# A change to a kernel

A Trainium2 kernel in raw Bass. Each change is traced through the code before it is run; then its result is given, and at the end why.

## The inputs

From the reference program:

~~~python
D_MODEL = 1024
BATCH = 1
SEQ = 256
DEPTH = 2
HEAD_DIM = 64
N_HEADS_TOTAL = D_MODEL // HEAD_DIM
N_HEADS_A = N_HEADS_TOTAL // 4
N_HEADS_B = N_HEADS_TOTAL // 4
N_HEADS_C = N_HEADS_TOTAL // 2
N_KV_C = N_HEADS_C // 4
N_IDX_HEADS = 4
IDX_DIM = HEAD_DIM
TOPK_MAX = 256
WINDOW = 128
BLOCK = 128
ROPE_THETA = 10000.0
NORM_EPS = 1e-6
MIX_WIDTH = N_HEADS_TOTAL * HEAD_DIM
D_FF = -(-8 * D_MODEL // (3 * 256)) * 256
_COLS = (N_HEADS_A * HEAD_DIM, HEAD_DIM, HEAD_DIM,
         N_IDX_HEADS * IDX_DIM, IDX_DIM, N_IDX_HEADS,
         N_HEADS_B * HEAD_DIM, N_HEADS_B * HEAD_DIM, N_HEADS_B * HEAD_DIM,
         N_HEADS_C * HEAD_DIM, N_KV_C * HEAD_DIM, N_KV_C * HEAD_DIM)
IN_COLS = sum(_COLS)
CTX_LEN = 256
GRID_W = 64
EPS = 1e-6
A_HEADS = 4
A_QK = 128
A_V = 256
A_WIDTH = A_HEADS * A_V
A_CHUNK = 64
F_BIAS_LO = 3.0
F_BIAS_HI = 6.0
B_HEADS = 8
B_QK = 64
B_V = 128
B_WIDTH = B_HEADS * B_V
B_QBLOCK = 128
ROPE_AXIS_DIM = B_QK // 2
C_GROUPS = 4
N_BRANCH = 3
def setup_inputs(seed=0):
    out = dict(first_inputs(seed))
    for name, value in second_inputs(seed + 1).items():
        if name != "x":
            out[name + "_2"] = value
    return out
def setup_inputs(seed=0):
    import zlib
    import numpy as np
    out = dict(_drawn_inputs(seed))
    spreads = {}
    factors = {'ln1': 3.11,
     'ln2': 6.24,
     'qn_a': 8.0,
     'kn_a': 8.0,
     'qn_c': 8.0,
     'kn_c': 8.0,
     'sinks': 8.0,
     'g_out': 5.735,
     'norm_w_2': 8.0,
     'b_ada_2': 3.649,
     'a_norm_w_2': 8.0,
     'q_norm_w_2': 8.0,
     'k_norm_w_2': 8.0,
     'lambda_q1_2': 8.0,
     'lambda_k1_2': 8.0,
     'lambda_q2_2': 6.339,
     'lambda_k2_2': 8.0,
     'subln_w_2': 8.0}
    for name, (base, spread) in spreads.items():
        noise = np.random.default_rng([zlib.crc32(name.encode()), seed]).standard_normal(out[name].shape)
        drawn = base * np.exp(spread * noise) if base else spread * noise
        out[name] = jnp.asarray(drawn.astype(out[name].dtype))
    for name, factor in factors.items():
        out[name] = (out[name] * factor).astype(out[name].dtype)
    return out
~~~

## The kernel

This version passes the check below. Parts that the changes do not touch are left out, as marked.

~~~python
import numpy as np
import concourse.bass as bass
from concourse import mybir
from contextlib import ExitStack
P = 128
T = 256
D = 1024
KC = D // P
DEPTH = 2
D_FF = 2816
FC = D_FF // P
BEGUN = 1
# ... lines 13 to 18 left out
V_UNITS, QK_UNITS, WO_UNITS, FF_UNITS, DOWN_UNITS = 4, 16, KC, 2 * FC, 3 * KC
FIRST_UNITS = V_UNITS + QK_UNITS + WO_UNITS + FF_UNITS + DOWN_UNITS
# ... lines 21 to 27 left out
LAYER_GROUPS = MOD1 * P // GROUP
FIRST_GROUPS = DEPTH * LAYER_GROUPS
GROUPS = FIRST_GROUPS + DEPTH * MOD2 * P // GROUP
STEPS = GROUPS * KC
LEAD = KC
BESIDE = LAYER_GROUPS
LAYER_STEPS = (2 + BESIDE) * KC, 3 * KC
BESIDE_HALVES = 2 * BESIDE * KC
BESIDE_FIRST = 2 * (LEAD + 2 * KC)
IN_UNITS = V_UNITS + QK_UNITS
# ... lines 38 to 44 left out
SOFT = SCORED[2:]
TILES = [("c0", 0), ("b", 0), ("c0", 1), ("b", 1), ("c1", 0), ("c1", 1), ("a", 0), ("a", 1)]
PARITY = {"c0": 0, "b": 1, "c1": 0, "a": 1}
QK_STEPS, TURN_STEPS = 8, 8
BEGINNING = (2, 3)
NORM_STEPS, WAITING_STEPS = 2, 3
# ... lines 51 to 56 stand in the diff
def _places(sizes):
    at, out = 0, {}
    for name, n in sizes:
        out[name] = at
        at += n
    return out, at
CONST, COMMON_W = _places([("ident", P), ("ones", P), ("heads", P)])
# ... lines 64 to 73 left out
def constants():
# ... lines 75 to 80 left out
    put("ident", np.eye(P, dtype=f))
# ... lines 82 to 105 left out
    put("causal", np.where(s <= q, 0, -BIG).astype(f).reshape(P, 2 * T))
    put("strict", np.where(s < q, 0, -BIG).astype(f).reshape(P, 2 * T))
    put("band", np.where((s <= q) & (q - s < 128), 0, -BIG).astype(f).reshape(P, 2 * T))
# ... lines 109 to 112 left out
    rows, more = angle(even), angle(odd)
    zero = np.ones((P, 1))
    tables = [np.cos(rows), zero, np.sin(rows[:, 1:]), np.cos(more), np.sin(more)]
# ... lines 116 to 120 left out
def build(nc, stream, mods, consts, consts2, par1, par2, lam, ccols, xT, ctxT, outT):
# ... lines 122 to 140 left out
    CA = sb("CA", [P, 3, KC])
# ... lines 142 to 144 left out
    M2 = sb("M2", [P, DEPTH, MOD2, 2])
    A2 = sb("A2", [P, DEPTH, KC, 2])
    COL = sb("COL", [P, 64])
# ... lines 148 to 154 left out
    OC = P1[:, :, :].rearrange("p a b -> p (a b)")[:, 0:16 * KC].rearrange("p (i a b) -> p i a b", i=4, a=KC)
# ... lines 156 to 160 left out
    ident, ones, heads = const("ident"), const("ones"), const("heads")
# ... lines 162 to 165 left out
    def work(at, *shape, of=WORK):
        n = int(np.prod(shape))
        v = of[:, at:at + n]
        names = "abcd"[:len(shape)]
        if len(shape) > 1:
            v = v.rearrange(f"p ({' '.join(names)}) -> p {' '.join(names)}",
                            **{names[i]: shape[i] for i in range(len(shape))})
        return v
# ... lines 174 to 181 left out
    RO, SN = work(11520, 2, 2, T), work(12544, 2, 2, T)
    WK = work(14336, 2, T)
    SQO = [work(at, T) for at in (14848, 14848 + T, 0, T)]
    PRX = [XX[:, 4 * n:4 * n + 4, 0:T] for n in range(2)]
    GATE = work(15360, 4, T)
# ... lines 187 to 193 stand in the diff
    CW = work(21504, KC, STRIP)
    RS = work(20480, 2, T)
    SQ = work(7168, KC, T)
    NX = work(9216, KC, T)
    STK = work(15360, 4, T)
# ... lines 199 to 205 left out
    YB = work(0, KC, 2 * T)
    KB = work(4096, KC, 2 * T)
    V2 = work(8192, 4, D)
# ... lines 209 to 237 left out
    PS = ctx.enter_context(nc.psum_tensor("PS", [P, 8, 512], f32))
# ... lines 239 to 245 left out
    mod_full = [sem(f"mod_full{i}") for i in range(4)]
    raw_far = [sem(f"lead_full_then_raw_far{h}") for h in range(4)]
    lead_full = raw_far + [sem(f"lead_full{h}") for h in range(8, 2 * LEAD)]
# ... lines 249 to 258 left out
    sticks, c_spread = sem("sticks"), sem("c_spread")
    mod_read = sem("mod_read")
# ... lines 261 to 280 left out
    c_copied, acc_done, ahi, a_done = (sem(n) for n in ("c_copied", "acc_done", "ahi", "a_done"))
# ... lines 282 to 293 left out
        def wait(self):
            self.eng.wait_ge(self.s, self.n)
# ... lines 296 to 317 left out
    def order(group):
        return group if group < LAYER_GROUPS else group - BESIDE
    def by_head(x):
        return x.rearrange("p (a b) -> p b a", a=2)
    def looped(eng, base, count, step, body):
        with eng.Fori(0, count // step) as i:
            for j in range(step):
                body(i, j)
    def stages(l):
        at, out = DEPTH * FIRST_UNITS + l * SECOND_UNITS, {}
# ... lines 328 to 361 left out
    def pieces(f, l):
        parts, last = unit_cuts(l), 8 * per_head(l) - 1
        if f < 0:
            return [(0, p) for p in range(len(parts))]
        begun = {1 + (x - 1) * last // 7: x for x in range(1, 8)}
        return [(begun[f - p], p) for p in range(len(parts)) if f - p in begun]
    def ended(f, l):
        return [x for x, p in pieces(f, l) if p == len(unit_cuts(l)) - 1]
    def ended_since(f, steps, l):
        return ended(f - steps, l) if f >= steps else []
# ... lines 372 to 378 left out
    def cells(d, l):
        return {x: n for n, x in enumerate((c, a) for c in range(4) for y, z in cover(d, c, l) for a in range(y, z))}
# ... lines 381 to 394 left out
    def second_pe(pe, feature_unit, token_pair, units_begun):
        def layer(l):
# ... lines 397 to 407 left out
            def filler():
                for half in range(2):
                    pe.wait_ge(lo_done[half], st["ag"] + 2)
                pe.matmul(PS[:, (st["ag"] + 1) % 4, 0:P], ident, ident, start=True, stop=True).then_inc(unit_done, 1)
# ... lines 412 to 423 left out
            for at, rows in ((0, GI), (32, TG)):
                for d in range(2):
                    for c in range(4):
                        to = at + (4 * d + c) * 4
                        last = pe.transpose(PS[:, 7, to:to + 4], rows[0:4, d, c * P:(c + 1) * P], ident[0:4, 0:4])
# ... lines 429 to 435 left out
            def spread(e):
                if e:
                    pe.wait_ge(nms, 8 * l + e)
                pe.matmul(PS[:, 6, t0:], PICK[0:64, e // 2:e // 2 + 1].broadcast_to([64, P]), CMX[0:64, e % 2, t0:],
# ... lines 440 to 451 left out
            def numerator(e, first):
# ... lines 453 to 457 left out
                elif past:
                    pe.wait_ge(post_done, past)
                for a in range(first, first + 2):
                    bank = pair_bank(e, first, l) + a - first
                    from_ = [c for c in range(4) if (c, a) in at]
                    for i, c in enumerate(from_):
# ... lines 464 to 565 left out
            steps, per = tiles(l), per_head(l)
            def score(f):
# ... lines 568 to 571 left out
                for m in range(2):
                    rows = slice(64 * m, 64 * m + 64)
# ... lines 574 to 693 left out
    def second_act(act, done, next_high, high_half, exponentials, sigmoids, gate_functions, inverse_root, chain, root, squared):
        def layer(l):
# ... lines 696 to 707 left out
            def copied(b, dst, lo, scale=1.0):
                def body(i, j):
                    done(b, i, j)
                    bank = (b + j) % 4
                    act.activation(dst[:, bass.ds(4 * i + j, 1), lo:], PS[:, bank:bank + 1, 0:2 * T - lo],
                                   ACT.Copy).then_inc(bank_read[bank], 1)
                    next_high(b, i, j)
                return body
            def values(b):
                def body(j):
                    done(b, 0, j)
                    bank, row = (b + j) % 4, j % 2 * 2
                    act.activation(V2[:, row:row + 2, (j // 2 * 2) * P:(j // 2 * 2 + 2) * P],
                                   PS[:, bank, :].rearrange("p (b c) -> p b c", b=2),
                                   ACT.Copy).then_inc(bank_read[bank], 1)
                    next_high(b, 0, j)
                return body
            def halves(b):
                def body(j):
                    done(b, 0, j)
                    bank = (b + j) % 4
                    if l == 0:
                        act.activation(FOLD[:, j % 4, :], PS[:, bank, T:2 * T], ACT.Copy).then_inc(f_copied, 1)
                    elif j % 2:
                        act.activation(FOLD[:, j % 4, :], PS[:, bank, 0:T], ACT.Copy).then_inc(bank_read[bank], 1)
# ... lines 733 to 753 left out
            for x in range(8):
# ... lines 755 to 759 left out
                if x == 7:
                    act.wait_ge(gdve, l + 1)
                    act.activation(CMX[0:4, :, :], CM[0:4, :, :], ACT.Copy).then_inc(cm_hi, 1)
                    act.activation(TG[0:4, :, :], TG[0:4, :, :], ACT.Exp, scale=-1.0).then_inc(gexp, 1)
            b = st["av"]
            for x in range(8):
                done(b, 0, x)
                row = x % 2 * 2
                act.activation(VH[:, row:row + 2, x // 2, 0:T], PS[:, (b + x) % 4, :].rearrange("p (b c) -> p b c", b=2),
                               ACT.Copy).then_inc(v_hi, 1)
# ... lines 770 to 772 left out
            def spread_copy(e):
# ... lines 774 to 777 left out
                act.activation(NMS[:, e % 2, t0:], PS[:, 6, t0:], ACT.Copy).then_inc(nms, 1)
# ... lines 779 to 793 left out
            def high(e):
                d, cut = e % 2, slice(0, len(cells(e % 2, l)))
                act.wait_ge(weighted, 8 * l + e + 1)
                act.activation(EBH[:, d, cut, :], EBF[:, d, cut, :], ACT.Copy).then_inc(ehi, 1)
# ... lines 798 to 834 left out
            for k in range(KC):
                act.wait_ge(gated, 24 * l + k + 1 + BEGUN)
                act.activation(Y2[:, 0, k, t0:], G[:, k, t0:], ACT.Copy).then_inc(yhi, 1)
            def z_gate(name, branch):
                b = st[name]
                def body(i, j):
# ... lines 841 to 846 left out
                    act.activation(Y2[:, 0, bass.ds(4 * i + j, 1), t0:], YB[:, bass.ds(4 * i + j, 1), t0:],
                                   ACT.Copy).then_inc(yhi, 1)
# ... lines 849 to 901 left out
            steps, tb, per = tiles(l), tile_base(l), per_head(l)
# ... lines 903 to 914 left out
            def head_out(h):
                act.wait_ge(pv2, tb + (h + 1) * per)
                act.activation(YB[:, h, t0:], PS[:, 6 + h % 2, t0:], ACT.Copy).then_inc(ob2, 1)
# ... lines 918 to 929 left out
            for f in range(len(steps)):
# ... lines 931 to 934 left out
                act.activation(WT[:, f % 2, 0:blocks, :],
                               PS[:, 4, 0:blocks * P].rearrange("p (a b) -> p a b", a=blocks),
                               ACT.Copy).then_inc(wt2, 1)
# ... lines 938 to 958 left out
            for x in range(4):
                take(2 * x)
                take(2 * x + 1)
                if x in (1, 2):
                    for k in range(4 * x - 4, 4 * x):
                        act.wait_ge(gated, 24 * l + 8 + k + 1 + BEGUN)
                        act.activation(Y2[:, 0, k, t0:], YB[:, k, t0:], ACT.Copy).then_inc(yhi, 1)
            merge("bmerge", 1)
            items, past, copied = fourier_items(l)
            for i in range(len(items)):
                act.wait_ge(f1, past + i + 1)
                act.activation(FOLD[:, i % 4, :], PS[:, 4 + i % 4, T:2 * T], ACT.Copy).then_inc(f_copied, 1)
            for i in range(len(items)):
# ... lines 972 to 975 left out
                act.activation(SINES[:, i % 4, :, 1:P], sines, ACT.Copy).then_inc(f_copied, 1)
            z_gate("cz", 2)
            def acc_high(k):
                act.wait_ge(acc_done, (2 * l + 1) * KC + k + 1 + BEGUN)
                act.activation(H2[:, 0, k, t0:], ACC[:, k, t0:], ACT.Copy).then_inc(ahi, 1)
# ... lines 981 to 995 left out
    def second_dve(dve, done, next_low, refine, chain, refined, squares_added):
        def layer(l):
# ... lines 998 to 1098 left out
            def post(e, first):
# ... lines 1100 to 1109 left out
                if d == 0:
                    dve.tensor_tensor(HT[:, h, first:first + 2, :], sums[:, :, 0:T],
                                      r[:, :, None].broadcast_to([P, 2, T]), ALU.mult).then_inc(post_done, 1)
# ... lines 1113 to 1169 left out
            def lows(name, count=8):
                b = st[name]
                looped(dve, b, count, 4, lambda i, j: next_low(b, i, j))
            def z_gate(name, branch):
# ... lines 1174 to 1187 left out
                looped(dve, b, 8, 4, body)
            def merge(name, branch, last=None):
# ... lines 1190 to 1208 left out
                if last is None:
                    looped(dve, b, 16, 4, body)
                    return
                looped(dve, b, 12, 4, body)
# ... lines 1213 to 1254 left out
            steps, tb, per = tiles(l), tile_base(l), per_head(l)
            def top(f):
                h, q = steps[f]
# ... lines 1258 to 1263 left out
            def combine(f):
                h, q = steps[f]
# ... lines 1266 to 1297 left out
            def scale_head(h):
                o = YB[:, h, t0:].rearrange("p (a b) -> p a b", b=P)
                dve.tensor_tensor(o, o, OC[:, 2, h, 2 * l:][:, :, None].broadcast_to([P, per, P]),
# ... lines 1301 to 1303 left out
            for f in range(len(steps)):
                combine(f)
                if f + 2 < len(steps):
# ... lines 1307 to 1313 left out
            for f in range(len(steps), len(steps) + per + 3):
# ... lines 1315 to 1317 left out
            sums, total_of, spread, var = (OC[:, i, :, 2 * l:] for i in (1, 0, 2, 3))
            chain(dve.scalar_tensor_tensor(spread, total_of, EPS, total_of, ALU.mult, ALU.mult))
            chain.wait()
            dve.scalar_tensor_tensor(var, sums, 1.0 / P, spread, ALU.mult, ALU.add).then_inc(var2, 1)
# ... lines 1322 to 1346 left out
            for i, (p, y) in enumerate(items):
# ... lines 1348 to 1350 left out
                for o, op in enumerate((ALU.add, ALU.subtract)):
# ... lines 1352 to 1356 left out
            for i, (p, y) in enumerate(items):
                dve.wait_ge(f_copied, copied + len(items) + i + 1)
                bank = PS[:, 4 + i % 4, :].rearrange("p (o t) -> p o t", o=2)
                rows = YB[:, 2 * y:2 * y + 2, p * T:(p + 1) * T]
                cosines, sines = (x.rearrange("p o (a b) -> p o a b", a=2)
                                  for x in (bank[:, :, 0:P], SINES[:, i % 4, :, :]))
                after = rows[:, :, P:T].rearrange("p o (b a) -> p o a b", a=2)
                until = rows[:, :, 1:P + 1][:, :, ::-1].rearrange("p o (b a) -> p o a b", a=2)
                chain(dve.tensor_tensor(after, cosines, sines, ALU.add))
                dve.tensor_copy(rows[:, :, 0:1], bank[:, :, P:P + 1])
# ... lines 1367 to 1376 left out
            def residual(i, j, squares=False):
# ... lines 1378 to 1381 left out
                for p in parts(l):
                    x = XX[:, bass.ds(4 * i + j, 1), p * T:(p + 1) * T]
                    ins = dve.scalar_tensor_tensor(x, PS[:, bank:bank + 1, p * T - t0:(p + 1) * T - t0],
                                                   M2[:, l, bass.ds(4 * i + (16 + j), 1), 1 - p], x, ALU.mult, ALU.add)
# ... lines 1386 to 1398 left out
    def finish(sp):
        for k in range(KC):
            u = stages(DEPTH - 1)["out"] + k
            sp.wait_ge(bank_read[u % 4], earlier(u) + 1)
        sp.dma_start(outT, X).then_inc(out_done, 16)
        sp.wait_ge(out_done, 16)
    @block.sync
    def _(sp):
        def modulation(s):
            for half in range(2):
                modulation_half(2 * s + half)
        def modulation_half(h):
            half = mods[h // 2, :, 2 * (h % 2):2 * (h % 2) + 2, :]
            beside = h - BESIDE_FIRST
            if 2 * LEAD <= h and beside < 4:
# ... lines 1414 to 1419 stand in the diff
                sp.dma_start(LEADING[h], half).then_inc(lead_full[h - 4], 16)
            else:
                sp.dma_start(GRING[:, h % 4, :, :], half).then_inc(mod_full[h % 4], 16)
        def unit(v, i=0):
            for half in range(2):
                g = 2 * v + half
                if g >= 4:
                    behind = 3 if WIDE_FROM + 2 <= v < WIDE_END + 2 else 1
                    sp.wait_ge(lo_done[half], 4 * i + (v - behind))
                cut = slice(half * KC // 2, (half + 1) * KC // 2)
                sp.dma_start(raw(v, half), stream[4 * i + v, :, cut, :]).then_inc(raw_signal(v, half), 16)
        def units(first, end):
            with sp.Fori(0, (end - first) // 4) as i:
                for j in range(4):
                    unit(first + j, i)
        def halves_behind(l, v):
            first = 0 if l == 0 else KC * (2 + BESIDE)
            ff, spent = IN_UNITS + WO_UNITS, QK_STEPS + TURN_STEPS
            steps = []
            if v < IN_UNITS + 5:
                places = (0, 0, 5, 7, 13, 15, IN_UNITS + 3, IN_UNITS + 3) if l else (
                    5, 7, 9, 11, 13, 15, IN_UNITS + 3, IN_UNITS + 3)
# ... lines 1442 to 1450 stand in the diff
            modulation(s)
        sp.dma_start(C[:, 0:COMMON_W], consts[:, 0:COMMON_W]).then_inc(common_in, 16)
        sp.dma_start(X, xT).then_inc(x_in, 16)
        sp.dma_start(P1[:, :, :], par1).then_inc(common_in, 16)
        for s in range(2, LEAD - 2):
# ... lines 1456 to 1458 left out
        for s in range(LEAD - 2, LEAD):
            modulation(s)
        for l in range(DEPTH):
            for v in range(PER):
                if l or v >= 4:
                    unit(l * PER + v)
                for h in halves_behind(l, v):
                    modulation_half(h)
                if l == 0 and v == 1:
                    for x in (2, 3):
                        unit(x)
# ... lines 1470 to 1476 stand in the diff
                    sp.dma_start(LAM, lam).then_inc(later_in, 16)
        u = DEPTH * PER
        units(u, total)
        finish(sp)
    @block.gpsimd
    def _(pool):
        def cosine(l, r):
# ... lines 1484 to 1493 left out
            cos = const("cos", T)[:, None, :].broadcast_to([P, chunks, T])
            pool.tensor_tensor(RO[:, r % 2, 0:chunks, :], F[:, at:at + chunks, :], cos, ALU.mult).then_inc(cosd, 1)
        cut = slice(KC // 2, KC)
# ... lines 1497 to 1508 left out
        def hidden(l, first):
            with pool.Fori(0, FF_UNITS // 4) as i:
                for j in range(4):
                    low(first + j, i)
                    if j % 2:
                        pool.wait_ge(ffhi, 2 * i + (l * FC + j // 2 + 1))
                        chunk = bass.ds(2 * i + j // 2, 1)
                        pool.tensor_tensor(HID[:, 1, chunk, :], GATE[:, 2:3, :], HID[:, 0, chunk, :].bitcast(f32),
                                           ALU.subtract).then_inc(ff_done, 1)
        first = 0
        for l in range(DEPTH):
            base, end = l * PER, l * PER + IN_UNITS + 4
            lows(first, base + 4)
            for x in range(IN_UNITS):
                low(base + x + 4)
                for r, after in enumerate((1, 4, 11, 13, 15, 17, 18)):
# ... lines 1525 to 1529 left out
            lows(end, end + WO_UNITS)
            hidden(l, end + WO_UNITS)
            first = end + WO_UNITS + FF_UNITS
        second_pool(pool, lows, first)
    @block.tensor
    def _(pe):
        def modulate(s):
            group, k = s // KC, s % KC
            if k == 0 and group:
                pe.wait_ge(group_read, order(group))
                if group == FIRST_GROUPS:
                    pe.wait_ge(cact, 3)
            for half in range(2):
                h = 2 * s + half
                if 4 <= h < 2 * LEAD:
                    pe.wait_ge(lead_full[h - 4], 16)
                else:
                    pe.wait_ge(mod_full[h % 4], 16 * (h // 4 + 1 if h < 4 else h // 4 + 2 - LEAD // 2))
                ring = LEADING[h] if h < 2 * LEAD else GRING[:, h % 4, :, :]
                for x in range(2):
                    at = (2 * half + x) * STRIP
                    if group < FIRST_GROUPS:
                        still = CA[:, 0, k:k + 1].broadcast_to([P, STRIP])
                    else:
                        still = CW[:, k, :]
                    last = pe.matmul(PS[at:at + STRIP, 7, :], still, ring[:, x, :],
                                     start=(k == 0), stop=(k == KC - 1))
                last.then_inc(mod_used, 1)
# ... lines 1558 to 1574 left out
        def units_begun(group, index, between=None):
            for u, moving, n in group:
                unit_wait(u, 0, 0)
            for k in range(KC):
                pe.wait_ge(nhi_done, index * KC + k + 1)
                for u, moving, n in group:
# ... lines 1581 to 1583 left out
            for x, (u, moving, n) in enumerate(group):
# ... lines 1585 to 1592 left out
        def token_pair(base, i, j, still, first, end, ready=None, only=None):
            u, half = base + j, (end - first) // 2
            blocks = range(end - first) if only is None else [only]
            for part in range(2):
                pe.wait_ge(lo_done[part], 4 * i + (u + 2))
# ... lines 1598 to 1629 left out
        def first_layer(l):
            base = l * PER
            at = LEAD + l * LAYER_STEPS[0]
# ... lines 1633 to 1642 left out
            if l == 0:
                for s in range(2):
                    modulate(s)
            norm_sums(0)
            for s in range(NORM_STEPS):
                if l:
                    modulate(at + s)
            if l == 0:
                for s in range(2, LEAD):
                    modulate(s)
# ... lines 1653 to 1687 left out
            def index_scores(n):
# ... lines 1689 to 1691 left out
                for p, h in enumerate(PLACE):
# ... lines 1693 to 1696 left out
            steps = iter(range(at + (NORM_STEPS if l else 0), at + QK_STEPS))
            for x in range(IN_UNITS):
                if x in (VALUES, VALUES + 2):
                    token_pair(base, 0, x, H1, 0, 2)
                elif x == 0:
                    units_begun([(base + y, H1, T) for y in range(BEGINNING[l])], 2 * l)
                elif x >= BEGINNING[l] and not VALUES < x < VALUES + 4:
# ... lines 1704 to 1723 left out
                if x in ((5, 9, 13) if l else (3, 5, 7, 11, 13)):
                    modulate(next(steps))
            at += QK_STEPS
            def score(i):
# ... lines 1728 to 1733 left out
                elif i < 4:
# ... lines 1735 to 1744 left out
                if name != "b":
                    m = (SELB if name == "a" else BAND)[:, n, 0:w][:, None, :].broadcast_to([P, 2, w])
                    for half in range(2):
                        pe.matmul(banks(n)[:, 2 * half:2 * half + 2, 0:w], IDB, m, start=True, stop=False)
                for p, h in enumerate(PLACE):
# ... lines 1750 to 1754 left out
            def turn(i):
# ... lines 1756 to 1763 left out
                for kb in range(n + 1):
                    for h in range(4):
                        last = pe.transpose(PS[:, 4 + kb, h * P:(h + 1) * P], src[:, h, kb * P:(kb + 1) * P], ident)
                last.then_inc(turned, 1)
            def weigh(i):
# ... lines 1769 to 1772 left out
                for p, h in enumerate(PLACE):
# ... lines 1774 to 1781 left out
            modulate(next(steps))
# ... lines 1783 to 1786 left out
            for s in steps:
                modulate(s)
            for i in range(8):
# ... lines 1790 to 1794 left out
                if i > 1:
                    modulate(at + i - 2)
            weigh(7)
            for s in range(TURN_STEPS - 2, TURN_STEPS):
                modulate(at + s)
            at += TURN_STEPS
            for k in range(KC):
                pe.wait_ge(o_scaled, 4 * l + k // 4 * 2 + 2)
                if k >= 6:
                    pe.wait_ge(olo, l * KC + k - 5)
                for n in range(2):
                    last = pe.transpose(PS[:, 1 + k % 6, n * P:(n + 1) * P],
                                        OT[:, n, 2 * k:2 * k + 2, :].rearrange("p a b -> p (a b)"), ident)
                last.then_inc(o_turned, 1)
# ... lines 1809 to 1830 stand in the diff
            b3 = b2 + FF_UNITS
            looped(pe, b3, DOWN_UNITS, 12, lambda i, j: down_unit(l, b3, i, j))
        pe.wait_ge(cact, 1)
        for l in range(DEPTH):
            first_layer(l)
        for l in range(DEPTH):
            second(l)
    @block.scalar
    def _(act):
        chain = Chain(act, act_chain)
        def split_high(u, i, rounds):
            for half in range(2):
                cut = slice(half * KC // 2, (half + 1) * KC // 2)
                raw_wait(act, u, half, 4 * rounds * i)
                act.activation(WH[:, u % 4, cut, :], raw(u, half), ACT.Copy).then_inc(hi_done, 1)
        def high_half(u, half):
            cut = slice(half * KC // 2, (half + 1) * KC // 2)
            raw_wait(act, u, half)
            act.activation(WH[:, u % 4, cut, :], raw(u, half), ACT.Copy).then_inc(hi_done, 1)
# ... lines 1850 to 1884 left out
        def norm(l, half):
# ... lines 1886 to 1889 left out
            root(RS[:, 1, :], PS[:, 6, 0:T], 1.0 / D, rstd_done)
# ... lines 1891 to 1901 left out
        def first_layer(l):
# ... lines 1903 to 1910 left out
            for x in range(IN_UNITS):
                bank, f = x % 4, x if x < VALUES else x - V_UNITS
                done(base, 0, x)
                if VALUES <= x < VALUES + 4:
                    act.activation(V[:, x % 2, (x // 2 - 2) * T:(x // 2 - 1) * T], PS[:, bank, 0:T],
                                   ACT.Copy).then_inc(bank_read[bank], 1)
                elif x in GAIN_OF:
                    g = PAR1["gain"] + GAIN_OF[x]
                    act.activation(F[:, f, :], PS[:, bank, 0:T], ACT.Copy, scale=P1[:, l, g:g + 1])
# ... lines 1920 to 1924 left out
                else:
                    act.activation(F[:, f, :], PS[:, bank, 0:T], ACT.Copy).then_inc(bank_read[bank], 1)
# ... lines 1927 to 1934 left out
            def exps(name, n):
# ... lines 1936 to 1942 left out
                for p in range(4):
                    last = act.activation(PR[:, n, p, 0:w], banks(n)[:, p, 0:w], ACT.Exp,
                                          bias=COL[:, c + 4 + p:c + 5 + p], scale=QRS[:, n, g, p:p + 1],
                                          accum_out=COL[:, c + 8 + p:c + 9 + p])
# ... lines 1947 to 1958 left out
            def turned_copy(i):
# ... lines 1960 to 1965 left out
                if n == 0:
                    act.activation(PT[:, g, 0, :, :], PS[:, 4, :].rearrange("p (a b) -> p a b", a=4),
                                   ACT.Copy).then_inc(pt_ready, 1)
                else:
                    act.activation(PT[:, g, 1:3, :, :], PS[:, 4:6, :].rearrange("p k (a b) -> p k a b", a=4),
                                   ACT.Copy).then_inc(pt_ready, 1)
            def heads_out(i):
# ... lines 1973 to 1977 left out
                act.activation(OT[:, n, at:at + 4, :], PS[:, 6, 0:T].rearrange("p (a b) -> p a b", a=4), ACT.Copy)
# ... lines 1979 to 2007 left out
            for k in range(KC):
                g = PAR1["gout"] + k
                act.wait_ge(o_turned, l * KC + k + 1)
                act.activation(OS[:, 0, k, :], PS[:, 1 + k % 6, 0:T], ACT.Copy,
                               scale=P1[:, l, g:g + 1]).then_inc(ohi, 1)
            b = base + IN_UNITS
            for k in range(KC):
                if k < KC - 1:
                    next_high(b, 0, k)
                evicted(act, b + k)
# ... lines 2018 to 2026 stand in the diff
                if j % 2 == 0:
                    act.activation(GATE[:, 0, :], PS[:, j, 0:T], ACT.Sigmoid).then_inc(ffsig, 1)
                    next_high(b2, i, j)
                else:
                    next_high(b2, i, j)
                    act.wait_ge(bank_read[j], i + (earlier(b2 + j) + 1))
                    act.activation(HID[:, 0, bass.ds(2 * i + j // 2, 1), :], GATE[:, 2:3, :],
                                   ACT.Copy).then_inc(ffhi, 1)
            sigmoids()
            looped(act, b2, FF_UNITS, 4, hidden)
            exponentials()
            b3 = b2 + FF_UNITS
# ... lines 2039 to 2061 left out
    def _(dve):
        chain = Chain(dve, dve_chain)
# ... lines 2064 to 2100 left out
        def norm(l, half):
            dve.wait_ge(rstd_done, 2 * l + half + 1)
            refined(RS[:, 1, :], RS[:, 0, :], PS[:, 6, 0:T], 1.0 / D)
            if l == 0 and half == 0:
# ... lines 2105 to 2107 left out
                extract(0)
# ... lines 2109 to 2120 left out
        def extract(g):
            dve.wait_ge(mod_used, 2 * KC * (order(g) + 1))
            dve.transpose(MT[:, :, :].rearrange("p m r -> p (m r)"), PS[:, 7, :]).then_inc(group_read, 1)
            dve.wait_ge(group_read, order(g) + 1)
            if g >= FIRST_GROUPS:
                m2 = M2[:, :, :, :].rearrange("p l m c -> p (l m) c")
                m = 16 * (g - FIRST_GROUPS)
                chain(dve.tensor_copy(m2[:, m:m + 16, :], MT[:, :, 0:STRIP:STRIP // 2]))
                return
            l, at = g // LAYER_GROUPS, 16 * (g % LAYER_GROUPS)
            bias = PAR1["bmod"] + at
            chain(dve.tensor_tensor(M1[:, l, at:at + 16], MT[:, :, 0], P1[:, l, bias:bias + 16], ALU.add))
            chain.wait()
            scales(l, at, at + 16)
# ... lines 2135 to 2142 left out
        def modulate(n):
            h = BESIDE_FIRST + n
            if n == 0:
                dve.wait_ge(c_copied, 1)
            else:
                dve.wait_ge(mod_read, n)
# ... lines 2149 to 2154 stand in the diff
            chain(dve.tensor_tensor(M1[:, 1, :], M1[:, 1, :], P1[:, 1, bias:bias + MOD1], ALU.add))
# ... lines 2156 to 2161 stand in the diff
                                        P2[:, :, PAR2["bada"]:PAR2["bada"] + MOD2], ALU.add)
            ins.then_inc(mods_ready, 1)
            dve.wait_ge(mods_ready, 1)
            for c in range(2):
                chain(dve.scalar_tensor_tensor(A2[:, :, :, c], M2[:, :, KC:2 * KC, c], 1.0,
                                               P2[:, :, PAR2["norm"]:PAR2["norm"] + KC], ALU.add, ALU.mult))
# ... lines 2168 to 2182 left out
        def first_layer(l):
            base = l * PER
            group = 1 + l * (LAYER_GROUPS + 2)
# ... lines 2186 to 2189 left out
            def rope(r):
                first, chunks = ROPES[r]
                turned_by = sin[:, None, :].broadcast_to([P, chunks, T])
# ... lines 2193 to 2208 left out
            def index_terms(n):
# ... lines 2210 to 2212 left out
                for p, h in enumerate(PLACE):
# ... lines 2214 to 2240 left out
            if l == 0:
                dve.wait_ge(consts_in, 16)
                dve.tensor_copy(BAND, const("band", 2 * T).rearrange("p (n t) -> p n t", n=2))
                dve.tensor_copy(IDB, ident).then_inc(band_done, 1)
            for x in range(IN_UNITS):
# ... lines 2246 to 2267 left out
            def stick_begin(n):
                w = P * (n + 1)
                m = strict[:, n, 0:w][:, None, :].broadcast_to([P, 4, w])
# ... lines 2271 to 2330 left out
            extract(group)
# ... lines 2332 to 2366 left out
            for half in range(2):
                for n in range(2):
                    cut = slice(8 * half, 8 * half + 8)
                    dve.tensor_tensor(OT[:, n, cut, :], OT[:, n, cut, :],
                                      OY[:, n, cut][:, :, None].broadcast_to([P, 8, 64]),
# ... lines 2372 to 2377 left out
            extract(group + 1)
            b = base + IN_UNITS
# ... lines 2380 to 2387 left out
            b2 = first = b + WO_UNITS
            def behind(j):
                return [n for n, at in enumerate(BESIDE_AT) if at == j]
            def hidden(b2, i, j):
                if j % 2 == 0:
                    next_low(b2, i, j)
                else:
                    done(b2, i, j)
                    x = (b2 - first) // 2 + j // 2
                    m = 2 * i + (l * FC + x + 1)
                    dve.wait_ge(ff_done, m - 1 + BEGUN)
                    dve.wait_ge(ffsig, m)
                    dve.tensor_tensor(GATE[:, 1, :], GATE[:, 0, :], PS[:, j - 1, 0:T], ALU.mult).then_inc(bank_read[j - 1], 1)
                    dve.wait_ge(bank_read[j - 1], i + (earlier(b2 + j - 1) + 1))
                    dve.tensor_tensor(GATE[:, 2, :], GATE[:, 1, :], PS[:, j, 0:T], ALU.mult).then_inc(bank_read[j], 1)
                    next_low(b2, i, j)
            if l == 0:
                for j in range(FF_UNITS):
                    hidden(b2, j // 4, j % 4)
# ... lines 2407 to 2417 stand in the diff
                dve.wait_ge(later_in, 16 * 3)
                columns2()
                lambdas()
            sums = SQ2[:, :, T:2 * T] if last else SQ
            for j in range(DOWN_UNITS):
                k, bank = j // 3, j // 3 % 4
# ... lines 2424 to 2430 left out
                for n in () if l else behind(FF_UNITS + j):
                    modulate(n)
                if l == 0 and FF_UNITS + j == BESIDE_AT[-1] + 1:
# ... lines 2434 to 2443 left out
        for at, signal in enumerate((ff_done, gated, acc_done)):
# ... lines 2445 to 2449 left out
        chain.wait()
        chain(dve.reciprocal(CT[:, 0, :, :], CT[:, 1, :, :]))
        chain.wait()
        dve.tensor_tensor(CA[:, :, :], CC[:, :, :], CT[:, 0, :, :], ALU.mult).then_inc(cact, 1)
        dve.wait_ge(cact, 1)
# ... lines 2455 to 2460 stand in the diff
    ctx.close()
def _units(w):
    k, n = w.shape
    return w.reshape(k // P, P, n // P, P).transpose(2, 1, 0, 3)
def _padded(w, n):
# ... lines 2466 to 2468 left out
def _weights(a):
    total = DEPTH * (FIRST_UNITS + SECOND_UNITS)
    s = np.zeros((total, P, KC, P), np.float32)
    at = 0
# ... lines 2473 to 2477 left out
    for l in range(DEPTH):
# ... lines 2479 to 2485 left out
        both = np.stack([a["w_gate"][l].reshape(D, FC, P), a["w_up"][l].reshape(D, FC, P)], 2)
        put(both.reshape(D, 2 * D_FF))
        down = _units(a["w_down"][l])
        for n in range(KC):
            for part in range(3):
                piece = down[n][:, part * KC:(part + 1) * KC]
                s[at, :, :piece.shape[1]] = piece
                at += 1
    for l in range(DEPTH):
# ... lines 2495 to 2497 left out
        g = np.zeros((D, 2 * P), np.float32)
# ... lines 2499 to 2501 left out
        put(np.stack([aq.reshape(D, 4, P), ak.reshape(D, 4, P)], 2).reshape(D, D))
# ... lines 2503 to 2505 left out
        def pairs(i, out):
            m = mg[:, i * D:(i + 1) * D].reshape(D, KC, P)
            put(np.stack([m, out.reshape(D, KC, P)], 2).reshape(D, 2 * D))
# ... lines 2509 to 2514 left out
        at_pair = np.arange(D).reshape(4, P, 2).transpose(0, 2, 1).reshape(-1)
# ... lines 2516 to 2520 left out
    return s
def _modulations(a):
    wide = np.concatenate([*a["w_mod"], *a["w_ada_2"]], axis=1)
    strips = wide.reshape(KC, P, GROUPS, 16, 4, STRIP)
    steps = strips.transpose(2, 0, 1, 4, 3, 5).reshape(STEPS, P, 4, 4 * P)
# ... lines 2526 to 2531 stand in the diff
def _parameters(a):
    p1 = np.zeros((P, DEPTH, PAR1_W), np.float32)
    p2 = np.zeros((P, DEPTH, PAR2_W), np.float32)
    def put(dst, places, l, name, v):
        dst[:, l, places[name]:places[name] + v.shape[1]] = v
    twice = lambda v: np.tile(v, 2)[:, None]
    for l in range(DEPTH):
# ... lines 2539 to 2543 left out
        put(p1, PAR1, l, "gout", _column(a["g_out"][l].reshape(-1)))
        put(p1, PAR1, l, "sinks", np.tile(a["sinks"][l].reshape(2, 4)[:, PLACE].reshape(1, 8), (P, 1)))
# ... lines 2546 to 2557 left out
def _laid_out(a):
# ... lines 2559 to 2561 left out
    chunked = lambda x: x.T.reshape(KC, P, T).transpose(1, 0, 2)
    return {"stream": _weights(a), "mods": _modulations(a), "consts": first, "consts2": second, "par1": p1, "par2": p2, "lam": lam,
            "ccols": cols, "xT": chunked(a["x"][0]), "ctxT": chunked(a["ctx_2"][0])}
def kernel(**inputs):
# ... lines 2566 to 2569 left out
    arrays = {k: np.ascontiguousarray(v) for k, v in _laid_out(a).items()}
# ... lines 2571 to 2575 left out
    return r.results[0]["outT"].transpose(1, 0, 2).reshape(D, T).T[None]
~~~

## The check

Each version is built for the chip and then run in the instruction-level simulator with its race detector on. The run must end, and the outputs must be finite and agree with the reference within bounds. A version can fail by a data race, a semaphore race, a deadlock, NaN or inf, wrong values, a read of memory that it has not written, or a refusal by the build. The simulator fills memory that was never written with NaN and refuses most reads of bytes that still belong to an earlier tile.

## Change 1, to the kernel above

~~~diff
--- before.py
+++ after.py
@@ -51,6 +51,9 @@
 FF_STEPS = KC
 WIDE_FROM, WIDE_TURNS = IN_UNITS + WO_UNITS + 4, (FIRST_UNITS - IN_UNITS - WO_UNITS) // 4
 WIDE_END = FIRST_UNITS + 4
+LAST_FIRST = 2 * (STEPS - KC)
+LAST_HALVES = 2 * KC
+LAST_AT = [3 + 2 * n for n in range(LAST_HALVES)]
 IN_FF = 30
 BESIDE_AT = [3 + n * 41 // IN_FF for n in range(IN_FF)] + [
     FF_UNITS + n * 18 // (BESIDE_HALVES - IN_FF) for n in range(BESIDE_HALVES - IN_FF)]
@@ -187,7 +190,7 @@
     GRING = work(16384, 4, 2, 4 * P)
     GFLAT = work(16384, 4, D)
     RAWS = [RAW[:, g, :, :] for g in range(4)] + [work(2 * D + g * 4 * P, KC // 2, P) for g in range(4)]
-    CB, UNREAD = work(0, D), work(D, D)
+    CB, UNREAD, CB_CTX = work(0, D), work(D, D), work(2 * D, D)
     LEADING = [GRING[:, h, :, :] for h in range(4)] + [
         work(at, 2, 4 * P) for at in (*range(0, 7168, 1024), *range(11264, 16384, 1024))]
     MT = work(20992, 16, STRIP)
@@ -1414,6 +1417,8 @@
                 sp.wait_ge(mod_used, h - 3)
             elif 4 <= beside < BESIDE_HALVES + 4:
                 sp.wait_ge(mod_read, beside - 3)
+            elif h >= LAST_FIRST + 4:
+                sp.wait_ge(mod_read, BESIDE_HALVES + h - LAST_FIRST - 3)
             elif beside >= 0:
                 sp.wait_ge(mod_used, h - BESIDE_HALVES - 3)
             if 4 <= h < 2 * LEAD:
@@ -1442,9 +1447,9 @@
                 steps = [x for x, at in enumerate(places) if v == at and at]
             elif v == IN_UNITS + 5:
                 steps = list(range(QK_STEPS, spent + NORM_STEPS))
-            elif l:
-                steps = [x for x in range(spent + NORM_STEPS, LAYER_STEPS[1]) if v == ff + 2 * (x - spent) - 1]
             halves = [2 * (LEAD + first + x) + half for x in steps for half in range(2)]
+            if l:
+                return halves + [LAST_FIRST + n + 4 for n, at in enumerate(LAST_AT[:-4]) if v == ff + at + 7]
             return halves + [BESIDE_FIRST + n + 4 for n, at in enumerate(BESIDE_AT) if l * PER + v == ff + at + 9]
         sp.dma_start(CC[:, :, :], ccols).then_inc(c_in, 16)
         for s in range(2):
@@ -1470,7 +1475,7 @@
                     sp.dma_start(C[:, COMMON_W:COMMON_W + FIRST_W], consts[:, COMMON_W:]).then_inc(consts_in, 16)
                 if l == 0 and v == IN_UNITS + WO_UNITS + 1:
                     sp.dma_start(P2[:, :, :], par2).then_inc(later_in, 16)
-                if l == DEPTH - 1 and v == IN_UNITS + WO_UNITS + 24:
+                if l == DEPTH - 1 and v == IN_UNITS + WO_UNITS + 30:
                     sp.wait_ge(turned, 8 * DEPTH)
                     sp.dma_start(XX[:, :, 0:T], ctxT).then_inc(later_in, 16)
                     sp.wait_ge(pv_done, 8 * DEPTH)
@@ -1809,22 +1814,19 @@
             b = base + V_UNITS + QK_UNITS
             looped(pe, b, WO_UNITS, 4, lambda i, j: feature_unit(b, i, j, OS, T, (olo, l * KC)))
             norm_sums(1)
-            if l:
-                for s in range(NORM_STEPS):
-                    modulate(at + s)
-            else:
+            for c, places in ((1, (4, 5)), (2, (3, 7))) if l else ((0, (4, 5)),):
                 for k in range(KC):
-                    last = pe.matmul(PS[:, 4 + k // 4, k % 4 * P:(k % 4 + 1) * P],
-                                     CA[:, 0, k:k + 1].broadcast_to([P, P]), ident, start=True, stop=True)
+                    last = pe.matmul(PS[:, places[k // 4], k % 4 * P:(k % 4 + 1) * P],
+                                     CA[:, c, k:k + 1].broadcast_to([P, P]), ident, start=True, stop=True)
                 last.then_inc(c_spread, 1)
-            b2, at = b + WO_UNITS, at + NORM_STEPS
+            b2 = b + WO_UNITS
             for j in range(2 * FF_STEPS):
                 if j == 0:
                     units_begun([(b2 + y, H1, T) for y in range(3)], 2 * l + 1)
                 elif j > 2:
+                    if l and j == 3:
+                        pe.wait_ge(c_copied, 3)
                     feature_unit(b2, 0, j, H1, T)
-                if l and j % 2 and j // 2 < FF_STEPS - NORM_STEPS:
-                    modulate(at + j // 2)
             b4 = b2 + 2 * FF_STEPS
             looped(pe, b4, FF_UNITS - 2 * FF_STEPS, 4,
                    lambda i, j: feature_unit(b4, i, j, H1, T))
@@ -2018,9 +2020,12 @@
                 squared(X[:, k, :], SQ[:, k, :])
             next_high(b, 0, KC - 1)
             norm(l, 1)
-            if l == 0:
-                act.wait_ge(c_spread, 1)
-                act.activation(CB, PS[:, 4:6, :].rearrange("p a b -> p (a b)"), ACT.Copy).then_inc(c_copied, 1)
+            act.wait_ge(c_spread, 1 + 2 * l)
+            act.activation(CB, PS[:, 4:6, :].rearrange("p a b -> p (a b)"), ACT.Copy).then_inc(c_copied, 1)
+            if l:
+                for part, bank in enumerate((3, 7)):
+                    last = act.activation(CB_CTX[:, part * 4 * P:(part + 1) * 4 * P], PS[:, bank, :], ACT.Copy)
+                last.then_inc(c_copied, 1)
             b2 = b + WO_UNITS
             def hidden(i, j):
                 done(b2, i, j)
@@ -2149,6 +2154,21 @@
             dve.wait_ge(mod_full[h % 4], 16 * (h // 4 + 2 - LEAD // 2))
             dve.scalar_tensor_tensor(UNREAD, GFLAT[:, h % 4, :], 1.0, CB, ALU.mult, ALU.mult,
                                      accum_out=M1[:, 1, n:n + 1]).then_inc(mod_read, 1)
+        def modulate_last(n):
+            h, m = LAST_FIRST + n, KC + n
+            if n == 0:
+                dve.wait_ge(c_copied, 3)
+            else:
+                dve.wait_ge(mod_read, BESIDE_HALVES + n)
+            dve.wait_ge(mod_full[h % 4], 16 * (h // 4 + 2 - LEAD // 2))
+            sides = ((0, CB), (1, CB_CTX)) if m < 2 * KC else ((0, CB),)
+            for c, spread in sides:
+                ins = dve.scalar_tensor_tensor(UNREAD, GFLAT[:, h % 4, :], 1.0, spread, ALU.mult, ALU.mult,
+                                               accum_out=M2[:, 1, m, c:c + 1])
+                if len(sides) > 1 and c == 0:
+                    chain(ins)
+                    chain.wait()
+            ins.then_inc(mod_read, 1)
         def modulated():
             dve.wait_ge(mod_read, BESIDE_HALVES)
             bias = PAR1["bmod"]
@@ -2156,6 +2176,7 @@
             chain.wait()
             scales(1, 0, MOD1)
         def columns2():
+            dve.wait_ge(mod_read, BESIDE_HALVES + LAST_HALVES)
             chain.wait()
             for c in range(2):
                 ins = dve.tensor_tensor(M2[:, :, :, c], M2[:, :, :, c],
@@ -2407,11 +2428,10 @@
                     for n in behind(j):
                         modulate(n)
             else:
-                begun = 2 * (KC - NORM_STEPS)
-                looped(dve, b2, begun, 4, lambda i, j: hidden(b2, i, j))
-                extract(group + 2)
-                b4 = b2 + begun
-                looped(dve, b4, FF_UNITS - begun, 4, lambda i, j: hidden(b4, i, j))
+                for j in range(FF_UNITS):
+                    hidden(b2, j // 4, j % 4)
+                    for n in [n for n, at in enumerate(LAST_AT) if at == j]:
+                        modulate_last(n)
             b3 = b2 + FF_UNITS
             last = l == DEPTH - 1
             if last:
@@ -2455,6 +2475,7 @@
         for c in range(2):
             cut = slice(c * STRIP // 2, (c + 1) * STRIP // 2)
             dve.tensor_copy(CW[:, :, cut], CA[:, 1 + c, :][:, :, None].broadcast_to([P, KC, STRIP // 2])).then_inc(cact, 1)
+        chain(dve.memset(M2[:, 1, 2 * KC:, 1], 0.0))
         for l in range(DEPTH):
             first_layer(l)
         second_dve(dve, done, next_low, refine, chain, refined, squares_added)
@@ -2526,6 +2547,8 @@
     rows = np.ascontiguousarray(a["w_mod"][1].T).reshape(BESIDE * KC, 2, P, D).transpose(0, 2, 1, 3)
     first = BESIDE_FIRST // 2
     steps[first:first + BESIDE * KC] = rows.reshape(BESIDE * KC, P, 4, 4 * P)
+    rows = np.ascontiguousarray(a["w_ada_2"][1][:, D:].T).reshape(KC, 2, P, D).transpose(0, 2, 1, 3)
+    steps[STEPS - KC:] = rows.reshape(KC, P, 4, 4 * P)
     return steps
 def _column(v):
     return v.reshape(-1, P).T
~~~

### Trace

1. The hunks in order.
- Constants: `LAST_FIRST`, `LAST_HALVES`, `LAST_AT`.
- `CB_CTX = work(2*D, D)`, words 2048..3071.
- SP: a `mod_read` wait for late halves; a new load schedule in layer 1; the `ctxT`/`LAM` loads move from v=52 to v=58.
- PE: layer-1 `modulate` of the last group removed; spread matmuls into banks 4, 5, 3, 7; a `c_copied` wait.
- ACT: copies to `CB` and `CB_CTX`.
- DVE: new `modulate_last`; a wait in `columns2`; FF loop unrolled, `extract(group + 2)` removed; a memset of `M2`.
- Host: last eight `mods` steps laid out as rows.

2. Numbers. `MOD1`, `MOD2` and `GROUP` are left out. The 16-wide extracts and `M2[:, 1, 2*KC:, 1]` fit 3 groups per layer and `MOD2`=24, so GROUPS=9 and STEPS=72. Then `BESIDE_FIRST`=48, `BESIDE_HALVES`=48, `LAST_FIRST`=128, `LAST_AT`=3,5,…,33, ff=28.

3. Are all sixteen halves loaded, and safely? At v=25 of layer 1, `range(QK_STEPS, spent + NORM_STEPS)` reaches x=16,17, giving halves 128..131. These take the branch `mod_used >= h - 48 - 3`, values 77..80. PE now runs steps 0..23 and 48..63, two increments each, 80 in total. Half 124, the earlier tenant of slot 0, is increment 48+29=77, and 80 is reached exactly. Halves 132..143 come from `LAST_AT[:-4]` at v=38,40,…,60. Half 132 waits `mod_read >= 49`, which is `modulate_last(0)`, the reader of slot 0. Half 138 waits 55 (n=6, slot 2). Half 143 waits 60 (n=11, slot 3). Each slot is free before it is refilled.

4. `mod_full` values. Slots get one load for h<4, none for 4..15, then one every four halves. For h=128, `16*(32+2-4)`=480 is 1+29 loads. For h=143 the slot-3 count is 1+32=33 loads, 528, matching `16*(35-2)`. One load per slot is in flight, so no early fill.

5. Can SP and DVE lock? `WIDE_END`=100 while layer-1 FF units are 124 and above, so `behind`=1. `token_pair` waits u+2 for two units, so unit v needs the low of v-2. `next_low` is left out; the Pool line `low(base + x + 4)` suggests a lead of four. At v=ff+a+7, SP needs the low of ff+a+5, made in `hidden` a+1, just after the `modulate_last` placed at a. That call needs half 128+n, issued at v=ff+a-1, eight units earlier. For n=15: a=33, issued at v=60, whose unit needs the low of 58 from j=26. No cycle forms.

6. The moved loads. v=58 lies inside the FF units and needs only DVE progress to about j=24. DVE waits `later_in >= 48` after j=43. Three DMAs, full count: unaffected.

7. Removed waits on PE. `modulate` at k=0 held `pe.wait_ge(group_read, order(group))`, which protected bank 7 from being overwritten during `extract(group + 1)`. The spread now writes bank 7 without it. Is the transpose finished? `extract` runs `dve.wait_ge(group_read, order(g) + 1)` straight after it, and is placed before the WO stage on DVE. ACT then runs `evicted(act, b + k)` and `squared(X[:, k, :], SQ[:, k, :])`, and PE runs `norm_sums(1)` before the spread. The bodies are left out, but the sums consume those squares, so the chain DVE, ACT, PE covers bank 7. `group_read` now ends at 5; no printed wait asks for 6.

8. Bank 3. WO units are 116..123, and 123 sits in bank 3. Its eviction precedes the square of k=7, hence `norm_sums(1)`, hence the spread. Afterwards `units_begun` uses 124..126, banks 0..2. Unit 127 is bank 3 and is held by `if l and j == 3: pe.wait_ge(c_copied, 3)`. The Trainium skill, "PSUM — Partial Sum Buffer", warns that two engines on one bank collide even on different columns; ACT reads 4, 5, 3, 7 while PE writes 0..2, and the norm readers use 6. Banks 4 and 5 were last read by the `OS` copies, which the WO units wait for through `olo`. The same `c_copied` wait orders all later PE writes to 4, 5, 7.

9. Counts. `c_spread`: 1 in layer 0, then 2 and 3; ACT waits `1 + 2*l`=3, carried by the last matmul, and that page states matmuls complete in program order. `c_copied`: 1, then 2 (`CB`), then 3 on the second `CB_CTX` copy. The bank-3 copy has no increment of its own and sits directly ahead on ScalarE's strict FIFO queue. PE and DVE both wait for 3. `c_copied` is declared beside second-stage semaphores; any use in left-out lines cannot be checked. Each spread matmul has `start=True, stop=True` on its own 128 columns; clearing bits leaves neighbouring data intact.

10. Aliasing of `CB_CTX`. It overlaps `RAWS[4]` and `RAWS[5]` (2048..3071). The wide window is 32 + 4·17 = 100, so the last use is at the very start of layer 1, long before the ACT write. `raw` is left out. Both halves of `CB_CTX` are written (0:512, 512:1024) before the first read at n=0.

11. DVE neighbours. For n<8 both sides write `UNREAD`: the first is followed by `chain(ins); chain.wait()`, the second increments `mod_read`. The next call waits `48 + n`: n=1 waits 49, n=15 waits 63, the total ends at 64. `columns2` waits 64 before it reads `M2`, which answers the same-engine stale-read warning in the Trainium skill, "VectorE: DVE Perf Modes". Both tensor inputs start at partition 0 in SBUF; `accum_out` is [P,1].

12. Is all of `M2` written? Groups 6 and 7 fill flat rows 0..31, that is layer 0 and layer 1 rows 0..7. The removed extract filled layer 1 rows 8..23. Now m=8..15 get both sides, m=16..23 get side 0, and the memset fills rows 16..23 of side 1, with `chain.wait()` calls following it. No unwritten element reaches `columns2`. The zeroed context gate matters only if `parts(1)` includes p=0 (`1 - p`); `parts` is left out, and the slices `2 * l:` show layer 1 dropping the context part.

13. Values. `CB[p, 128k+q] = CA[q, c, k]`. `CW` put `CA[:, 1+c]` into side c; here c=1 goes to `CB` (side 0) and c=2 to `CB_CTX` (side 1), the same pairing. Host rows: half n holds columns D+128n.. of `w_ada_2[1]`, partition p one column, D values, matching m=8+n. In the unrolled `hidden`, j=13 gives m=6+22+0+1=29; the old b4 loop gave 0+22+6+1=29. Equal.

14. Weighing. No printed line yields a certain fault: counts close exactly, slots and banks are ordered, `M2` is complete. The riskiest new access is the spread into banks 7 and 3 without the old `group_read` wait, closed by the wait inside `extract` and the chain into `norm_sums(1)`, and on the far side by `pe.wait_ge(c_copied, 3)`. Residual risk is a race or semaphore clash in left-out lines. The version is expected to pass.

Verdict before the run: it passes the check (chance of passing: 73 in 100).

### Result

The version deadlocked.

~~~text
DeadlockException: Deadlock detected!
simulate(): machine quiescent with 36 timeline(s) still parked — deadlock:
  core 0 I-1364: parked on SemWait { wait: SyncWait { sync_type: semaphore, id: 110, ant_name: Some("hi_done"), wait_mode: sem_ge_imm, wait_value: Some(202), wait_reg: None }, receive_overhead_ns: 35 }
  core 0 I-15137: parked on SemWait { wait: SyncWait { sync_type: semaphore, id: 113, ant_name: Some("unit_done"), wait_mode: sem_ge_imm, wait_value: Some(97), wait_reg: None }, receive_overhead_ns: 8 }
  core 0 I-19549: parked on SemWait { wait: SyncWait { sync_type: semaphore, id: 110, ant_name: Some("hi_done"), wait_mode: sem_ge_imm, wait_value: Some(201), wait_reg: None }, receive_overhead_ns: 7 }
  core 0 I-3935: parked on SemWait { wait: SyncWait { sync_type: semaphore, id: 119, ant_name: Some("mod_full1"), wait_mode: sem_ge_imm, wait_value: Some(352), wait_reg: None }, receive_overhead_ns: 29 }
[cut]
~~~

## Trying a fix

The third printed entry, `mod_full1` at 352, is 16·22. With `LEAD` = 8, `16 * (h // 4 + 2 - LEAD // 2)` gives h = 97, the second half of step 48, which PE reads in `norm_sums(0)`'s wake in layer 1. The load belongs to `BESIDE_FIRST + n + 4` with n = 45. `BESIDE_AT[45:]` is 59, 60, 61, so `ff + at + 9` is 96, 97, 98. As `PER` is 96, these fall in layer 1 at v = 0, 1, 2. The new `if l: return halves + [LAST_FIRST ...]` leaves before that list, so halves 97, 98, 99 are never loaded. `unit_done` 97 asks for unit 96, behind PE's stop; the two `hi_done` waits, 202 and 201, concern unit 100 and likely follow from it. The rest is cut. A repair can give layer 1 both lists; restoring it there keeps the old places.

~~~diff
--- before.py
+++ after.py
@@ -1450,5 +1450,5 @@
             halves = [2 * (LEAD + first + x) + half for x in steps for half in range(2)]
             if l:
-                return halves + [LAST_FIRST + n + 4 for n, at in enumerate(LAST_AT[:-4]) if v == ff + at + 7]
+                halves += [LAST_FIRST + n + 4 for n, at in enumerate(LAST_AT[:-4]) if v == ff + at + 7]
             return halves + [BESIDE_FIRST + n + 4 for n, at in enumerate(BESIDE_AT) if l * PER + v == ff + at + 9]
         sp.dma_start(CC[:, :, :], ccols).then_inc(c_in, 16)
~~~

Layer 1 again loads halves 97, 98, 99 at v = 0, 1, 2, before half 100 at v = 5, as in the passing kernel. Their waits, `mod_read` 46 to 48, are met by layer 0's `modulate`. The late list starts at v = 38, so the lists never meet, and the slot counts then reach 480 to 528 as the last halves need. The risk left is a fault the early stop hid: a race on `CB_CTX` or banks 3 and 7, or wrong `M2` values. Chance of passing: 83 in 100.

The patched version passed the check.

The run confirms that with `halves +=` the missing loads return and nothing hidden by the stop fails; the patched version was not run on a chip. The patch cures the fault and gives up no part of the change. The `mod_full1` entry is the fourth printed in the message, not the third. "As `PER` is 96" rests on a left-out line: the value is `FIRST_UNITS`, taken to be equal. That the `hi_done` waits follow from PE's stop stays a guess.

## Why change 1 failed

A load list that runs past the end of a layer must be returned on both layers' paths. The factor `l * PER` in the final `return` of `halves_behind` makes one list serve both. In the passing kernel every branch, the `if v < IN_UNITS + 5` one taken at v = 0, 1, 2 included, only set `steps` and fell through to that `return`, which protected the last loads. A chip would hang as well (not run): by the code no increment can meet the wait.

The trace in hindsight. Step 3 asked "Are all sixteen halves loaded, and safely?" and checked only halves 128..143. No step asked what the new `return` stops executing; step 1 called it "a new load schedule in layer 1". Evaluating the last entry of `BESIDE_AT` in the skipped condition would have shown a position past the end of layer 0.

Step 4 is false as a result: "Slots get one load for h<4, none for 4..15, then one every four halves." Slots 1, 2 and 3 each lack one load, so the 33 loads counted for h=143 are not all issued. Step 3's "80 is reached exactly" is right as arithmetic but presumes that PE passes step 48, where it stops. Step 14's "counts close exactly" rested on these. Its "No printed line yields a certain fault" is false too: the new `return` and the line it skips are both printed in the diff. The patched version shows that the rest of the schedule in steps 3 and 4 runs to its end once that fall-through is back.

To carry over. When a change adds an early return or branch to a function that schedules DMA loads, evaluate the skipped lines for every index on the new path and list the loads that vanish. Then count each ring semaphore from the loads actually issued, not from the regular pattern.
